# A change to a kernel

A Trainium2 kernel in raw Bass. Each change is traced through the code before it is run; then its result is given, and at the end why.

## The inputs

From the reference program:

~~~python
D_MODEL = 1024
BATCH = 1
SEQ = 512
DEPTH = 1
DEC_BATCH = 8
DEC_SEQ = 1
PAST_LEN = 1024
PAGE_SIZE = 128
N_META = 16
NORM_EPS = 1e-6
RW_HEAD = 64
RW_DIM = D_MODEL // 2
RW_HEADS = RW_DIM // RW_HEAD
W_LORA = 64
A_LORA = 64
G_LORA = 128
RW_PROJ = 3 * RW_DIM + W_LORA + A_LORA + G_LORA
RW_LN_EPS = 64e-5
DA_DK = 64
DA_DV = 2 * DA_DK
DA_DIM = D_MODEL // 2
DA_HEADS = DA_DIM // DA_DV
DA_QK = DA_HEADS * 2 * DA_DK
DA_V = DA_HEADS * DA_DV
Q_BLOCK = 128
IN_WIDTH = RW_PROJ + 2 * DA_QK + DA_V + 2 * D_MODEL
N_KEYS = 128
N_EXPERTS = N_KEYS * N_KEYS
PEER_HEADS = 8
PEER_TOPK = 16
PEER_DQ = 256
PEER_DHALF = PEER_DQ // 2
PEER_BLOCK = 256
kernel_name = "rwkv7_diffattn_peer_hybrid_step"
F32 = jnp.float32
~~~

The reference program's inputs, by name, type and shape:

~~~text
x_prompt: float32 [1, 512, 1024]
x_sample: float32 [8, 1, 1024]
cache_k: float32 [1, 80, 128, 4, 2, 64]
cache_v: float32 [1, 80, 128, 4, 128]
state_wkv: float32 [1, 8, 8, 64, 64]
state_shift: float32 [1, 8, 1792]
page_table: int32 [8, 8]
meta: float32 [16, 1024]
norm1_g: float32 [1, 1024]
w_in: float32 [1, 1024, 5376]
rw_mu: float32 [1, 1792]
rw_w0: float32 [1, 512]
rw_w2: float32 [1, 64, 512]
rw_a0: float32 [1, 512]
rw_a2: float32 [1, 64, 512]
rw_g2: float32 [1, 128, 512]
rw_kk: float32 [1, 512]
rw_ka: float32 [1, 512]
rw_rk: float32 [1, 8, 64]
rw_ln_g: float32 [1, 512]
rw_ln_b: float32 [1, 512]
w_rw_br: float32 [1, 512, 1024]
da_qn_g: float32 [1, 64]
da_kn_g: float32 [1, 64]
da_lam: float32 [1, 4, 64]
da_subln_g: float32 [1, 128]
w_da_br: float32 [1, 512, 1024]
w_out: float32 [1, 1024, 1024]
norm2_g: float32 [1, 1024]
peer_wq: float32 [1, 1024, 2048]
peer_subkeys: float32 [1, 2, 128, 128]
peer_u: float32 [1, 16384, 1024]
peer_v: float32 [1, 16384, 1024]
~~~

## The kernel

This version passes the check below. Parts that the changes do not touch are left out, as marked.

~~~python
import math
from contextlib import ExitStack
import concourse.bass as bass
from concourse import mybir
F32 = mybir.dt.float32
F32R = mybir.dt.float32r
U32 = mybir.dt.uint32
I32 = mybir.dt.int32
ALU = mybir.AluOpType
ACT = mybir.ActivationFunctionType
AX = mybir.AxisListType
P = 128
D = 1024
KD = D // P
META, SEQ, DEC = 16, 512, 8
NP_ = META + SEQ
T = NP_ + DEC
TQ = SEQ + DEC
TT = 5
RW_HEAD, RW_DIM, RW_PROJ = 64, 512, 1792
RB = RW_DIM // P
RWT = RW_PROJ // P
C = 64
# ... lines 24 to 26 left out
HA, DV = 4, 128
PAGE, NPAGE, PAST = 128, 8, 1024
HC = 2 * HA
PH, TOPK, KEYS = 8, 16, 128
# ... lines 31 to 42 left out
class Stage:
# ... lines 44 to 50 left out
        for sem in self.sems:
            self.nc.sync.sem_clear(sem)
    def sb(self, name, shape, dt=F32):
        return self.ctx.enter_context(self.nc.sbuf_tensor(f"{self.name}_{name}", shape, dt))
    def ps(self, name, shape, dt=F32):
        return self.ctx.enter_context(self.nc.psum_tensor(f"{self.name}_{name}", shape, dt))
    def sem(self, name):
        self.sems.append(self.ctx.enter_context(self.nc.semaphore(f"{self.name}_{name}")))
        return self.sems[-1]
    def block(self):
        return self.ctx.enter_context(self.nc.Block())
class Chain:
    def __init__(self, eng, sem, i=None, per=0):
        self.eng, self.sem, self.n, self.i, self.per = eng, sem, 0, i, per
    def at(self, n):
        return n if self.i is None else self.i * self.per + n
# ... lines 67 to 73 left out
def sc(nc):
    return nc.scalar.activation
# ... lines 76 to 90 left out
        blk = s.block()
# ... lines 92 to 151 left out
        def _(act):
            act.wait_ge(dots, 2)
            sc(nc)(ls[:, :], ls[:, :], ACT.Exp).then_inc(exps, 1)
        @blk.tensor
        def _(pe):
            pe.wait_ge(params, 16 * nload)
            pe.wait_ge(made, 1)
            nc.tensor.transpose(pt[:, 0:NPAR], rows[0:NPAR, :], c["ident"][0:NPAR, 0:NPAR]).then_inc(turned, 1)
# ... lines 160 to 165 left out
        blk = s.block()
        xp, xs, me = ins["x_prompt"][0], ins["x_sample"][:, 0, :], ins["meta"]
        @blk.sync
        def _(sp):
            sp.dma_start(xt[0:META, 0, :], me).then_inc(rows, 16)
            sp.dma_start(xt[META:P, 0, :], xp[0:P - META, :]).then_inc(rows, 16)
            sp.dma_start(xt[:, 1:4, :], xp[P - META:4 * P - META, :].rearrange("(j p) d -> p j d", p=P)).then_inc(rows, 16)
            sp.dma_start(xt[0:META, 4, :], xp[4 * P - META:SEQ, :]).then_inc(rows, 16)
            sp.dma_start(xt[META:META + DEC, 4, :], xs).then_inc(rows, 16)
        @blk.tensor
        def _(pe):
            pe.wait_ge(rows, 5 * 16)
            for n in range(2 * TT):
                j, half = n // 2, n % 2
                w = min(P, T - P * j)
                if n >= 4:
                    pe.wait_ge(copied, n - 3)
                for q in range(4):
                    last = nc.tensor.transpose(pt[n % 4][:, q, 0:w], xt[0:w, j, (4 * half + q) * P:(4 * half + q + 1) * P],
                                               c["ident"][0:w, 0:w])
                last.then_inc(turned, 1)
        @blk.vector
        def _(dve):
            for n in range(2 * TT):
                j, half = n // 2, n % 2
                w = min(P, T - P * j)
                dve.wait_ge(turned, n + 1)
                nc.vector.tensor_copy(xT[:, 4 * half:4 * half + 4, j * P:j * P + w], pt[n % 4][:, :, 0:w]).then_inc(copied, 1)
def channel_norm(nc, name, c, src, x0, n, gcol, dst):
    h = n // 2
    with Stage(nc, name) as s:
# ... lines 197 to 200 left out
        blk = s.block()
        @blk.scalar
        def _(act):
            for k in range(KD):
                sc(nc)(sq[:, k, :], src[:, k, x0:x0 + n], ACT.Square).then_inc(squared, 1)
            act.wait_ge(summed, 1)
            sc(nc)(rs[:, :].rearrange("p (a b) -> p a b", a=2), ms[:, :, 0:h], ACT.Sqrt, bias=c["eps"][:, 0:1],
                   scale=1.0 / D).then_inc(rooted, 1)
        @blk.tensor
        def _(pe):
            for k in range(KD):
                pe.wait_ge(squared, k + 1)
                for a in range(2):
                    last = nc.tensor.matmul(ms[:, a, 0:h], c["ones"][:, :], sq[:, k, a * h:a * h + h],
                                            start=(k == 0), stop=(k == KD - 1))
            last.then_inc(summed, 1)
        @blk.vector
        def _(dve):
            dve.wait_ge(rooted, 1)
            nc.vector.reciprocal(rs[:, :], rs[:, :]).then_inc(inv, 1)
            dve.wait_ge(inv, 1)
            for k in range(KD):
                nc.vector.scalar_tensor_tensor(out=dst[:, k, :], in0=src[:, k, x0:x0 + n],
                                               scalar=c["par"][:, gcol + k:gcol + k + 1], in1=rs[:, :],
                                               op0=ALU.mult, op1=ALU.mult)
def linear(nc, name, w, col0, tiles, x, x0, kc, n, engine, evacuate, extra=None):
    h = n // 2
    wv = w.rearrange("(c p) n -> p c n", p=P)
    with Stage(nc, name) as s:
# ... lines 230 to 232 left out
        loaded, highs, lows, done, out = ([s.sem(f"{m}{b}") for b in range(2)] for m in ("loaded", "highs", "lows", "done", "out"))
        xhigh, xlow = s.sem("xhigh"), s.sem("xlow")
        tmp = extra(s) if extra else None
        blk = s.block()
        @blk.sync
        def _(sp):
            with sp.Fori(0, tiles // 2) as i:
                for b in range(2):
                    sp.wait_ge(lows[b], i + 1)
                    sp.dma_start(wt[b][:, :, :], wv[:, :, bass.ds(i * (2 * P) + (col0 + b * P), P)]).then_inc(loaded[b], 16)
        @blk.gpsimd
        def _(pool):
            for b in range(2):
                pool.sem_inc(lows[b], 1)
            with pool.Fori(0, tiles // 2) as i:
                for b in range(2):
                    pool.wait_ge(highs[b], i + 1)
                    nc.gpsimd.tensor_tensor(wl[b][:, :, :], wt[b][:, :, :], wh[b][:, :, :].bitcast(F32), ALU.subtract).then_inc(lows[b], 1)
# ... lines 251 to 279 left out
        def _(act):
            for k in range(kc):
                sc(nc)(xh[:, k, :], x[:, k, x0:x0 + n], ACT.Copy).then_inc(xhigh, 1)
            if engine == "scalar":
                take(act)
            else:
                split(act, lambda dst, src: sc(nc)(dst, src, ACT.Copy))
        @blk.vector
        def _(dve):
            for k in range(kc):
                dve.wait_ge(xhigh, k + 1)
                nc.vector.tensor_tensor(xl[:, k, :], x[:, k, x0:x0 + n], xh[:, k, :].bitcast(F32), ALU.subtract).then_inc(xlow, 1)
            if engine == "scalar":
                split(dve, nc.vector.tensor_copy)
            else:
                take(dve)
# ... lines 296 to 308 left out
        blk = s.block()
        z = PAD
        @blk.sync
        def _(sp):
            sp.dma_start(shr[:, :], ins["state_shift"][0]).then_inc(loaded, 16)
            sp.wait_ge(tok, 1)
            sp.dma_start(outs["shift_prompt"][0], last9[0:1, :]).then_inc(stored, 16)
            sp.dma_start(outs["shift_sample"][0], last9[1:DEC + 1, :]).then_inc(stored, 16)
            sp.wait_ge(stored, 32)
        @blk.tensor
        def _(pe):
            for m in range(RWT):
                last = nc.tensor.transpose(pb[:, m // 4, (m % 4) * P:(m % 4 + 1) * P],
                                           proj[:, m, z + NP_ - 1:z + T], c["ident"][:, :])
            last.then_inc(turned, 1)
            pe.wait_ge(loaded, 16)
            for m in range(RWT):
                last = nc.tensor.transpose(pa[:, m, :], shr[:, m * P:(m + 1) * P], c["ident"][0:DEC, 0:DEC])
            last.then_inc(turned, 1)
        @blk.scalar
        def _(act):
            act.wait_ge(turned, 1)
            sc(nc)(last9[:, :], pb[:, :, :].rearrange("p a b -> p (a b)")[:, 0:RW_PROJ], ACT.Copy).then_inc(tok, 1)
# ... lines 332 to 355 left out
        blk = s.block()
# ... lines 357 to 359 left out
        def _(sp):
            sp.dma_start(w2[0:64, :], ins["rw_w2"][0]).then_inc(loaded, 16)
            sp.dma_start(w2[64:128, :], ins["rw_a2"][0]).then_inc(loaded, 16)
            sp.dma_start(g2[:, :], ins["rw_g2"][0]).then_inc(loaded, 16)
# ... lines 364 to 437 left out
def rwkv_chunks(nc, c, proj, rw, yT, outs, scratch):
# ... lines 439 to 441 left out
    with Stage(nc, "chunk") as s:
        W = [P, RB, C]
# ... lines 444 to 449 left out
        eP, eN, eA, W0, U, S = (s.sb(n, W) for n in ("eP", "eN", "eA", "W0", "U", "S"))
        srow = W0
        at, bt, kt, rt, vc, AkT, RbT, RkT, XT, V, Bt, Kt = (
# ... lines 453 to 458 left out
        first = [0, 8, 0]
# ... lines 460 to 464 left out
        D = MASKED_ + 3 * (NL - 1) - 1
        PR = 1 + 2 * (NL - 1)
        DB, PB = 7, 4
        blk = s.block()
# ... lines 469 to 499 left out
                    nc.tensor.matmul(out[0:32, 0, 0:1], c["ones"][:, 0:32], c["ones"][:, 0:1], start=True, stop=True)
# ... lines 501 to 604 left out
        def _(sp):
            sp.wait_ge(final, 1)
            for e in range(2):
                dst = outs["wkv_prompt"][0, 0].rearrange("(m e) v k -> e v m k", e=2)
                sp.dma_start(dst[e], srow[64 * e:64 * e + 64, :, :]).then_inc(stored, 16)
            sp.wait_ge(stored, 32)
def rwkv_sample(nc, c, proj, rw, yT, ins, outs, scr):
    N = RW_HEAD
    with Stage(nc, "step") as s:
# ... lines 614 to 616 left out
        HV = N // 2
# ... lines 618 to 625 left out
        py = s.ps("py", [P, RB, DEC])
# ... lines 627 to 629 left out
        blk = s.block()
# ... lines 631 to 654 left out
        def _(act):
            sc(nc)(vt[:, 0, :, :], rw["lw"][:, :, z], ACT.Exp).then_inc(dec, 1)
            act.wait_ge(turned, 1)
            for q in range(6):
                sc(nc)(vr[:, q, :], pt[:, q, :], ACT.Copy).then_inc(rows, 1)
        @blk.tensor
        def _(pe):
            pe.wait_ge(dec, 1)
            pe.wait_ge(step, 5)
            for q in range(6):
                for m in range(RB):
                    last = nc.tensor.transpose(pt[:, q, m * P:(m + 1) * P], vt[:, q, m, :], c["ident"][:, :])
            last.then_inc(turned, 1)
            pe.wait_ge(again, 16)
            for m in range(RB):
                last = nc.tensor.transpose(py[:, m, :], yr[:, m * P:(m + 1) * P], c["ident"][0:DEC, 0:DEC])
            last.then_inc(yturn, 1)
        @blk.vector
        def _(dve):
            chain = Chain(dve, step)
            W = [P, HV, N]
# ... lines 676 to 695 left out
def rwkv_output(nc, c, rw, yT, yo):
    H = TQ // 2
    with Stage(nc, "rwout") as s:
        d = s.sb("d", [P, RB, TQ])
        sq = s.sb("sq", [P, RB, TQ])
        pm = [s.ps(f"pm{m}", [P, 2, 512]) for m in range(4)]
        mean, cent, var, root, step = s.sem("mean"), s.sem("cent"), s.sem("var"), s.sem("root"), s.sem("step")
        blk = s.block()
# ... lines 704 to 718 left out
        def _(act):
            for m in range(4):
                act.wait_ge(var, m + 1)
                sc(nc)(halves(sq[:, m, :]), pm[m][:, :, 0:H], ACT.Sqrt, bias=c["eps"][:, 1:2], scale=1.0 / RW_HEAD).then_inc(root, 1)
# ... lines 723 to 738 left out
def attention_inputs(nc, ins, c, proj, xn, v_tok, outs, vnew):
# ... lines 740 to 742 left out
    with Stage(nc, "qkv") as s:
# ... lines 744 to 746 left out
        pm = [s.ps(f"pm{n}", [P, 2, 512]) for n in range(2)]
# ... lines 748 to 751 left out
        loaded, done, out = s.sem("loaded"), s.sem("done"), s.sem("out")
        blk = s.block()
# ... lines 754 to 756 left out
        def _(act):
            for n in range(8):
                sc(nc)(sq[:, n, :], proj[:, 14 + n, z], ACT.Square).then_inc(squared, 1)
            def values(j):
                act.wait_ge(done, j + 1)
                sc(nc)(v_tok[0:tokens[j], j, :], acc[j % 2][0:tokens[j], :], ACT.Copy).then_inc(out, 1)
            for n in range(8):
                act.wait_ge(summed, n + 1)
                sc(nc)(halves(sq[:, n, :]), pm[n % 2][:, :, 0:H], ACT.Sqrt, bias=c["eps"][:, 0:1], scale=1.0 / 64).then_inc(root, 1)
# ... lines 766 to 770 left out
        def _(pe):
            def values(j):
# ... lines 773 to 779 left out
                last.then_inc(done, 1)
# ... lines 781 to 829 left out
def load_pages(eng, cache, pages, at, dst, sem):
    for pg in range(NPAGE):
        page = eng.value_load(pages[0:1, bass.ds(at + pg, 1)], min_val=0, max_val=cache.shape[0] - 1)
        eng.dma_start(dst[:, pg, :], cache[bass.ds(page, 1)].rearrange("o p x -> p (o x)")).then_inc(sem, 16)
def attend_prompt(nc, ins, c, proj, v_tok, oT, past):
    WM = NP_
    with Stage(nc, "att") as s:
        dist = s.sb("dist", [P, WM])
        S = [[s.sb(f"S{b}{e}", [P, WM]) for e in range(2)] for b in range(2)]
        A = s.sb("A", [P, WM])
# ... lines 840 to 846 left out
        blk = s.block()
# ... lines 848 to 852 left out
        def _(sp):
            sp.dma_start(past["pages"][:, :], ins["page_table"].rearrange("b n -> (b n)").unsqueeze(0)).then_inc(ptab, 16)
            sp.wait_ge(ptab, 16)
            for b in range(2):
                load_pages(sp, past["ck"], past["pages"], b * NPAGE, past["K"][b], fetched)
            sp.wait_ge(fetched, 16 * 2 * NPAGE)
        @blk.gpsimd
        def _(pool):
            nc.gpsimd.iota(dist[:, :], pattern=[[-1, WM]], base=META + 3 * P, channel_multiplier=1,
                           allow_small_or_imprecise_dtypes=True).then_inc(built, 1)
            pool.wait_ge(built, 1)
            nc.gpsimd.affine_select(out=dist[:, :], in_=dist[:, :], compare_op=ALU.is_ge, fill=MASKED, base=META + 3 * P,
                                    pattern=[[-1, WM]], channel_multiplier=1).then_inc(built, 1)
# ... lines 866 to 896 left out
        def _(act):
            def exponents(n):
                w = width(steps[n][1])
                for e in range(2):
                    act.wait_ge(biased, 2 * n + e + 1)
                    x = S[n % 2][e][:, 0:w]
                    sc(nc)(x, x, ACT.Exp, bias=st[n % 2][:, e, 0:1], accum_out=st[n % 2][:, e, 1:2]).then_inc(expd, 1)
            def result(n):
                h, i = steps[n]
                act.wait_ge(summed, n + 1)
                sc(nc)(oT[:, h, i * P:(i + 1) * P], pO[:, 0:P], ACT.Copy).then_inc(taken, 1)
            exponents(0)
            exponents(1)
            for n, (h, i) in enumerate(steps):
                act.wait_ge(turned, n + 1)
                sc(nc)(AT[:, 0:i + 1, :], pT[:, 0:i + 1, :], ACT.Copy)
                sc(nc)(AT[0:META, i + 1, :], pT[0:META, i + 1, :], ACT.Copy).then_inc(copied, 1)
# ... lines 914 to 917 left out
        def _(dve):
# ... lines 919 to 932 left out
            for n, (h, i) in enumerate(steps):
# ... lines 934 to 940 left out
                nc.vector.scalar_tensor_tensor(out=A[:, 0:w], in0=x[0][:, 0:w], scalar=q[:, 0, 2:3], in1=A[:, 0:w],
                                               op0=ALU.mult, op1=ALU.add).then_inc(mixed, 1)
                if n + 2 < len(steps):
                    bias_and_maximum(n + 2)
def attend_sample(nc, c, proj, oT, past, vnew):
    zs = PAD + NP_
    with Stage(nc, "dec") as s:
        K, V, vn, pages = (past[n] for n in ("K", "V", "vn", "pages"))
        Q = s.sb("Q", [P, DEC, 512])
        bias = s.sb("bias", [P, NPAGE, 2, HA])
# ... lines 951 to 957 left out
        at = s.sb("at", [P, NPAGE, HA])
# ... lines 959 to 971 left out
        blk = s.block()
# ... lines 973 to 980 left out
        def _(sp):
            for b in range(2):
                sp.sem_inc(kin[b], 16 * NPAGE)
            with sp.Fori(1, DEC // 2) as i:
                for b in range(2):
                    sp.wait_ge(kfree[b], i)
                    load_pages(sp, past["ck"], pages, i * (2 * NPAGE) + b * NPAGE, K[b], kin[b])
        @blk.gpsimd
        def _(pool):
# ... lines 990 to 997 left out
            with pool.Fori(0, DEC // 2) as i:
                for b in range(2):
                    pool.wait_ge(vfree[b], i + 1)
                    load_pages(pool, past["cv"], pages, i * (2 * NPAGE) + b * NPAGE, V[b], vin[b])
                    pool.dma_start(vn[b][:, :], vnew[bass.ds(i * 2 + b, 1), :]).then_inc(vin[b], 16)
        @blk.tensor
        def _(pe):
            for b in range(2):
                pe.sem_inc(vfree[b], 1)
# ... lines 1007 to 1015 left out
                last = nc.tensor.matmul(pN[0:HC, b:b + 1], qk[:, b, :, :].rearrange("p e h -> p (e h)"), c["ones"][:, 0:1],
                                        start=True, stop=True)
# ... lines 1018 to 1028 left out
            def values(i, off):
# ... lines 1030 to 1033 left out
                for pg in range(NPAGE):
                    nc.tensor.matmul(pO[:, :], at[:, pg, :], V[b][:, pg, :], start=(pg == 0), stop=False)
# ... lines 1036 to 1043 left out
            pe.sem_inc(kept, 1)
# ... lines 1045 to 1052 left out
        def _(act):
            for b in range(DEC):
                act.wait_ge(qrep, b + 1)
                sc(nc)(Q[:, b, :], pQ[b % 2][:, :], ACT.Copy).then_inc(qcop, 1)
            act.wait_ge(newc, 1)
            def lay(i, off):
                act.wait_ge(turned, i * 2 + (off + 1))
                sc(nc)(rows[:, 0:PAST], pR[:, :], ACT.Copy).then_inc(laid, 1)
                sc(nc)(rows[:, PAST:PAST + 1], new[:, bass.ds(i * 2 + off, 1)], ACT.Copy).then_inc(laid, 1)
            def exponent(i, off):
                act.wait_ge(maxed, i * 2 + (off + 1))
                sc(nc)(rows[:, :], rows[:, :], ACT.Exp, bias=st[:, 0:1], accum_out=st[:, 1:2]).then_inc(expd, 1)
            def weights(i, off):
                act.wait_ge(backt, i * 2 + (off + 1))
                sc(nc)(at[:, :, :], pA[:, :, :], ACT.Copy).then_inc(astep, 1)
                act.wait_ge(astep, i * 2 + (off + 1))
                sc(nc)(atn[:, :], pA1[:, 0:HA], ACT.Copy).then_inc(bcop, 1)
            def keep(i, off):
                b = off % 2
                act.wait_ge(summed, i * 2 + (off + 1))
                sc(nc)(orow[:, bass.ds(i * 2 + off, 1), :], pO[:, :].unsqueeze(1), ACT.Copy).then_inc(kept, 1)
                act.sem_inc(vfree[b], 1)
            def first(i, off):
# ... lines 1076 to 1085 left out
            sequences(act, first, middle, last_one)
        @blk.vector
        def _(dve):
# ... lines 1089 to 1095 left out
            for h in range(HA):
                chain(nc.vector.tensor_scalar(bias[:, :, :, h], bias[:, :, :, h], -SLOPE[h], None, ALU.mult))
            chain(nc.vector.tensor_scalar(comb[:, :], comb0[:, :], 2.0, None, ALU.is_equal))
            chain(nc.vector.tensor_scalar(comb0[:, :], comb0[:, :], 1.0, None, ALU.is_equal))
            nc.vector.scalar_tensor_tensor(out=comb0[:, :], in0=comb[:, :], scalar=c["lam"][0:HC, 1:2], in1=comb0[:, :],
                                           op0=ALU.mult, op1=ALU.add).then_inc(prods, 1)
# ... lines 1102 to 1105 left out
            def product(i, off):
                b = off % 2
                dve.wait_ge(kin[b], (i + (off // 2 + 1)) * (16 * NPAGE))
                nc.vector.tensor_tensor(K[b][:, :, :], K[b][:, :, :],
                                        Q[:, bass.ds(i * 2 + off, 1), :].to_broadcast([P, NPAGE, 512]), ALU.mult).then_inc(dstep, 1)
            def reduce(i, off, n):
                b = off % 2
                dve.wait_ge(dstep, i * 6 + n)
                nc.vector.tensor_reduce(Sc[:, :, :, :].rearrange("p g e h -> p g h e"),
                                        K[b][:, :, :].rearrange("p g (h e d) -> p g h e d", h=HA, e=2), AX.X, ALU.add).then_inc(dstep, 1)
            def bias_add(i, off, n):
                b = off % 2
                dve.wait_ge(dstep, i * 6 + n)
                dve.sem_inc(kfree[b], 1)
                nc.vector.tensor_tensor(Sc[:, :, :, :], Sc[:, :, :, :], bias[:, :, :, :], ALU.add).then_inc(sdone, 1)
# ... lines 1121 to 1123 left out
            def scale(i, off, n):
# ... lines 1125 to 1128 left out
            def first(i, off):
# ... lines 1130 to 1134 left out
            def middle(i, off):
# ... lines 1136 to 1139 left out
                scale(i, off - 1, n + 3)
                bias_add(i, off, n + 2)
            def last_one(i, off):
                maximum(i, off)
                scale(i, off, 2 + 3 + 1)
            sequences(dve, first, middle, last_one)
            dve.wait_ge(gathered, 1)
            nc.vector.tensor_copy(oT[:, :, SEQ:TQ], pN[:, 0:HA * DEC].rearrange("p (h b) -> p h b", h=HA)).then_inc(taken, 1)
def head_norm(nc, c, oT):
    H = TQ // 2
    with Stage(nc, "subln") as s:
        sq = s.sb("sq", [P, HA, TQ])
        pm = [s.ps(f"pm{h}", [P, 2, 512]) for h in range(HA)]
        squared, summed, root, step = (s.sem(n) for n in ("squared", "summed", "root", "step"))
        blk = s.block()
        g = PCOL["da_subln_g"]
        @blk.scalar
        def _(act):
            for h in range(HA):
                sc(nc)(sq[:, h, :], oT[:, h, :], ACT.Square).then_inc(squared, 1)
            for h in range(HA):
                act.wait_ge(summed, h + 1)
                sc(nc)(halves(sq[:, h, :]), pm[h][:, :, 0:H], ACT.Sqrt, bias=c["eps"][:, 0:1], scale=1.0 / DV).then_inc(root, 1)
        @blk.tensor
        def _(pe):
            for h in range(HA):
                pe.wait_ge(squared, h + 1)
                for a in range(2):
                    last = nc.tensor.matmul(pm[h][:, a, 0:H], c["ones"][:, :], sq[:, h, a * H:a * H + H], start=True, stop=True)
                last.then_inc(summed, 1)
        @blk.vector
        def _(dve):
            chain = Chain(dve, step)
            for h in range(HA):
                dve.wait_ge(root, h + 1)
                chain(nc.vector.reciprocal(sq[:, h, :], sq[:, h, :]))
                chain(nc.vector.scalar_tensor_tensor(out=oT[:, h, :], in0=oT[:, h, :], scalar=c["par"][:, g:g + 1], in1=sq[:, h, :],
                                                     op0=ALU.mult, op1=ALU.mult))
                chain(nc.vector.tensor_scalar(oT[:, h, :], oT[:, h, :], 1.0 - LAM_INIT, None, ALU.mult))
def split_columns(nc, x, hi, lo):
    with Stage(nc, "split") as s:
        cut = s.sem("cut")
        blk = s.block()
        @blk.scalar
        def _(act):
            for k in range(KD):
                sc(nc)(hi[:, k, :], x[:, k, :], ACT.Copy).then_inc(cut, 1)
        @blk.vector
        def _(dve):
            for k in range(KD):
# ... lines 1190 to 1197 stand in the diff
    wv = ins["peer_wq"][0].rearrange("(c p) n -> p c n", p=P)
    with Stage(nc, "pick") as s:
        wt = [s.sb(f"w{b}", [P, KD, P]) for b in range(2)]
        kr = s.sb("kr", [P, 2, P])
        kT = s.sb("kT", [P, 2, P])
        qT = s.sb("qT", [P, 2, TQ])
        S = [s.sb(f"S{g}", [P, TT * 2, KEYS])[0:w] for g in range(2)]
        S2 = [s.sb(f"S2{b}", [P, KEYS])[0:w] for b in range(2)]
        v = [s.sb(f"v{g}", [P, TT, 2, TOPK])[0:w] for g in range(2)]
        ix = s.sb("ix", [P, TT, 2, TOPK], U32)[0:w]
        ixf = [s.sb(f"ixf{g}", [P, TT, 2, TOPK])[0:w] for g in range(2)]
        cand = [s.sb(f"cand{g}", [P, TT, TOPK, TOPK])[0:w] for g in range(2)]
        cand2 = [s.sb(f"cand2{b}", [P, TOPK * TOPK])[0:w] for b in range(2)]
        best = s.sb("best", [P, TT, PH, TOPK])[0:w]
        ci = s.sb("ci", [P, TT, TOPK], U32)[0:w]
# ... lines 1213 to 1217 left out
        acc = s.ps("acc", [P, 4, 512])
        pS = s.ps("pS", [P, 12, KEYS])
        pk = s.ps("pk", [P, 512])
# ... lines 1221 to 1223 left out
        loaded, done, queried = ([s.sem(f"{n}{e}") for e in range(2)] for n in ("loaded", "done", "queried"))
        blk = s.block()
        NEG = -3.0e38
        @blk.sync
        def _(sp):
            sp.dma_start(kr[:, :, :], ins["peer_subkeys"][0].rearrange("c k d -> k c d")).then_inc(keys, 16)
            with sp.Fori(0, PH) as i:
                for e in range(2):
                    sp.wait_ge(done[e], i + 1)
                    sp.dma_start(wt[e][:, :, :], wv[:, :, bass.ds(i * (2 * P) + e * P, P)]).then_inc(loaded[e], 16)
        @blk.tensor
        def _(pe):
            for e in range(2):
                pe.sem_inc(done[e], 1)
# ... lines 1238 to 1242 left out
            with pe.Fori(0, PH) as i:
                for e in range(2):
# ... lines 1245 to 1250 left out
                    last.then_inc(done[e], 1)
# ... lines 1252 to 1267 left out
        def _(act):
            act.wait_ge(kturn, 1)
            sc(nc)(kT[:, :, :], pk[:, 0:2 * P].rearrange("p (e k) -> p e k", e=2), ACT.Copy).then_inc(kcop, 1)
            for e in range(2):
                act.sem_inc(queried[e], 1)
            act.sem_inc(copied, 1)
            act.sem_inc(scored, 1)
            with act.Fori(0, PH // 2) as i:
                for g in range(2):
                    act.wait_ge(scored, i * 2 + (g + 1))
                    for e in range(2):
                        act.wait_ge(done[e], i * 2 + (g + 2))
                        sc(nc)(halves3(qT[:, e:e + 1, :]), acc[:, 2 * e:2 * e + 2, 0:h2], ACT.Copy).then_inc(queried[e], 1)
                    act.wait_ge(scored, i * 2 + (g + 2))
                    act.wait_ge(halved, i * 2 + (g + 1))
                    sc(nc)(S[g][:, :, :], pS[0:w, 0:2 * TT, :], ACT.Copy).then_inc(copied, 1)
# ... lines 1284 to 1287 left out
            for q in range(3):
                sc(nc)(eT[:, q, :].rearrange("p (j t) -> p j t", j=TT), slots[:, q * TT:(q + 1) * TT, 0:w], ACT.Copy).then_inc(taken, 1)
        @blk.gpsimd
        def _(pool):
            def pairs(i, off):
                g = off % 2
                pool.wait_ge(halved, i * 2 + (off + 3))
                nc.gpsimd.tensor_tensor(cand[g][:, :, :, :], v[g][:, :, 0, :].unsqueeze(3).to_broadcast([w, TT, TOPK, TOPK]),
                                        v[g][:, :, 1, :].unsqueeze(2).to_broadcast([w, TT, TOPK, TOPK]), ALU.add).then_inc(paired, 1)
            def look(i, off):
                g = off % 2
                for e in range(2):
                    pool.wait_ge(matched, i * 4 + (off * 2 + e + 1))
                    nc.gpsimd.tensor_tensor(one[e][:, :, :, :], one[e][:, :, :, :],
                                            ixf[g][:, :, e, :].unsqueeze(2).to_broadcast([w, TT, TOPK, TOPK]),
                                            ALU.mult).then_inc(looked, 1)
            pairs(0, 0)
            with pool.Fori(0, PH // 2 - 1) as i:
# ... lines 1306 to 1312 left out
        def _(dve):
            chain = Chain(dve, step)
            dve.sem_inc(halved, 2)
# ... lines 1316 to 1335 left out
            def key_indices(h):
                for e in range(2):
                    dve.wait_ge(looked, 2 * h + e + 1)
                    chain(nc.vector.tensor_reduce(ex[:, :, e, h, :], one[e][:, :, :, :], AX.X, ALU.add))
            best_of_halves(0)
            indices(0)
            for h in range(PH):
# ... lines 1343 to 1352 left out
                           for j in js])
                chain(nc.vector.tensor_scalar(r[:, 0, :, :], ci[:, :, :], 4, None, ALU.logical_shift_right))
                chain(nc.vector.tensor_scalar(r[:, 1, :, :], ci[:, :, :], TOPK - 1, None, ALU.bitwise_and))
                chain(nc.vector.tensor_copy(rf[:, :, :, :], r[:, :, :, :]))
                iota = c["iota"][0:w, 0:TOPK].unsqueeze(1).to_broadcast([w, TT * TOPK, TOPK])
                for e in range(2):
                    pick = rf[:, e, :, :].rearrange("p j a -> p (j a)").unsqueeze(2).to_broadcast([w, TT * TOPK, TOPK])
                    nc.vector.tensor_tensor(one[e][:, :, :, :].rearrange("p j a b -> p (j a) b"), pick, iota,
                                            ALU.is_equal).then_inc(matched, 1)
            nc.vector.tensor_tensor(ex[:, :, 2, :, :], best[:, :, :, :], best[:, :, :, 0:1].to_broadcast([w, TT, PH, TOPK]),
                                    ALU.subtract).then_inc(shifted, 1)
            key_indices(PH - 1)
            dve.wait_ge(expd, 1)
            chain(nc.vector.tensor_reduce(z[:, :, :], ex[:, :, 2, :, :], AX.X, ALU.add))
            chain(nc.vector.reciprocal(z[:, :, :], z[:, :, :]))
# ... lines 1368 to 1388 stand in the diff
                sp.wait_ge(ready, n + 1)
# ... lines 1390 to 1466 stand in the diff
    uv = ins["peer_u"][0].rearrange("(a b) d -> a b d", b=KEYS)
    vv = ins["peer_v"][0].rearrange("(a b) d -> a b d", b=KEYS)
    with Stage(nc, "experts") as s:
        U = [s.sb(f"U{b}", [P, 2, D]) for b in range(2)]
        V = [s.sb(f"V{b}", [P, 2, D]) for b in range(2)]
        M = [s.sb(f"M{b}", [P, 2, TQ]) for b in range(2)]
        UH = [s.sb(f"UH{e}", [P, KD, P], F32R) for e in range(2)]
        UL = [s.sb(f"UL{e}", [P, KD, P], F32R) for e in range(2)]
        VH = [s.sb(f"VH{b}", [P, 2, D], F32R) for b in range(2)]
        VL = [s.sb(f"VL{b}", [P, 2, D], F32R) for b in range(2)]
        G = [s.sb(f"G{e}", [P, TQ]) for e in range(2)]
        GH = [s.sb(f"GH{b}", [P, 2, TQ], F32R) for b in range(2)]
        GL = [s.sb(f"GL{b}", [P, 2, TQ], F32R) for b in range(2)]
        pU = [s.ps(f"pU{a}", [P, 4, P]) for a in range(2)]
        pH = [s.ps(f"pH{a}", [P, 512]) for a in range(2)]
        pV = [s.ps(f"pV{a}", [P, 512]) for a in range(4)]
# ... lines 1483 to 1486 left out
        blk = s.block()
        class Pair:
            def __init__(self, off, i=None):
                self.off, self.i, self.b = off, i, off % 2
            def count(self, per, n):
                return per * self.off + n if self.i is None else self.i * (2 * per) + (per * self.off + n)
# ... lines 1493 to 1496 left out
        def schedule(eng, first, body, tail):
            first()
            with eng.Fori(0, NQ // 2 - 1) as i:
                for off in range(2):
                    body(Pair(off, i), Pair(off + 1, i), Pair(off + 2, i))
            tail()
        def load(sp, q):
            k = q.b
            at = bass.ds(q.count(2, 0), 2)
            if q.after(2):
                sp.wait_ge(turned, q.count(4, -4))
            sp.dma_start(U[k][:, :, :], uv[:, at, :]).then_inc(u_in[k], 16)
            if q.after(2):
                sp.wait_ge(gated, q.count(2, -2))
            sp.dma_start(M[k][:, :, :], mscr[:, at, :]).then_inc(m_in[k], 16)
            if q.after(2):
                sp.wait_ge(v_lo, q.count(1, -1))
            sp.dma_start(V[k][:, :, :], vv[:, at, :]).then_inc(v_in[k], 16)
        @blk.sync
        def _(sp):
            schedule(sp, lambda: (load(sp, Pair(0)), load(sp, Pair(1))), lambda p, q, r: load(sp, r), lambda: None)
        def turn(pe, q, st):
# ... lines 1519 to 1521 left out
            if q.after(1) or st >= 2:
                pe.wait_ge(u_lo, q.count(4, st - 1))
# ... lines 1524 to 1526 left out
        def product_u(pe, q):
            for e in range(2):
                pe.wait_ge(u_lo, q.count(4, 2 * e + 2))
                for a in range(2):
                    if q.after(1) or e:
                        pe.wait_ge(gelued, q.count(4, 2 * e + a - 1))
# ... lines 1533 to 1538 left out
        def product_v(pe, q, n):
            k, a = n // 2, n % 2
            if n == 0:
                pe.wait_ge(v_lo, q.count(1, 1))
                pe.wait_ge(g_lo, q.count(2, 2))
            pe.wait_ge(added, q.count(16, n + 1))
# ... lines 1545 to 1550 left out
        def _(pe):
            def first():
# ... lines 1553 to 1557 left out
            def body(p, q, r):
                product_u(pe, q)
                for n in range(16):
                    if n % 4 == 0:
                        turn(pe, r, n // 4)
                    product_v(pe, p, n)
# ... lines 1564 to 1568 left out
            schedule(pe, first, body, tail)
        def cut_u(act, q, st):
            e, a = st // 2, st % 2
            act.wait_ge(turned, q.count(4, st + 1))
            if q.after(1):
                act.wait_ge(hidden, q.count(4, 2 * e - 2))
            sc(nc)(UH[e][:, 4 * a:4 * a + 4, :], pU[a][:, :, :], ACT.Copy).then_inc(u_hi, 1)
        def cut_v(act, q):
            act.wait_ge(v_in[q.b], q.loads())
            if q.after(2):
                act.wait_ge(summed, q.count(16, -16))
            sc(nc)(VH[q.b][:, :, :], V[q.b][:, :, :], ACT.Copy).then_inc(v_hi, 1)
        def gelu(act, q, e):
            for a in range(2):
                act.wait_ge(hidden, q.count(4, 2 * e + a + 1))
                if q.after(1):
                    act.wait_ge(g_lo, q.count(2, e - 1))
                sc(nc)(G[e][:, a * H:(a + 1) * H], pH[a][:, 0:H], ACT.Gelu).then_inc(gelued, 1)
        def cut_g(act, q, e):
            act.wait_ge(gated, q.count(2, e + 1))
            if q.after(2):
                act.wait_ge(summed, q.count(16, -16))
            sc(nc)(GH[q.b][:, e, :], G[e][:, :], ACT.Copy).then_inc(g_hi, 1)
        @blk.scalar
        def _(act):
# ... lines 1594 to 1598 left out
            def first():
# ... lines 1600 to 1605 left out
            def body(p, q, r):
                hidden_values(q)
                cut_u(act, r, 0)
                cut_g(act, q, 1)
                for st in range(1, 4):
                    cut_u(act, r, st)
# ... lines 1612 to 1614 left out
            schedule(act, first, body, tail)
        def rest_g(pool, q, e):
            pool.wait_ge(g_hi, q.count(2, e + 1))
            nc.gpsimd.tensor_tensor(GL[q.b][:, e, :], G[e][:, :], GH[q.b][:, e, :].bitcast(F32), ALU.subtract).then_inc(g_lo, 1)
        def rest_v(pool, q):
            pool.wait_ge(v_hi, q.count(1, 1))
            nc.gpsimd.tensor_tensor(VL[q.b][:, :, :], V[q.b][:, :, :], VH[q.b][:, :, :].bitcast(F32), ALU.subtract).then_inc(v_lo, 1)
        @blk.gpsimd
        def _(pool):
            def all_of(q):
                rest_v(pool, q)
                rest_g(pool, q, 0)
                rest_g(pool, q, 1)
            schedule(pool, lambda: all_of(Pair(0)), lambda p, q, r: all_of(q), lambda: all_of(Pair(NQ - 1)))
        def rest_u(dve, q, st):
            e, a = st // 2, st % 2
            dve.wait_ge(u_hi, q.count(4, st + 1))
            nc.vector.tensor_tensor(UL[e][:, 4 * a:4 * a + 4, :], pU[a][:, :, :], UH[e][:, 4 * a:4 * a + 4, :].bitcast(F32),
                                    ALU.subtract).then_inc(u_lo, 1)
        def gate(dve, q, e):
            dve.wait_ge(m_in[q.b], q.loads())
            dve.wait_ge(gelued, q.count(4, 2 * e + 2))
            nc.vector.tensor_tensor(G[e][:, :], G[e][:, :], M[q.b][:, e, :], ALU.mult).then_inc(gated, 1)
        def add(dve, q, n):
            k, a = n // 2, n % 2
            dve.wait_ge(summed, q.count(16, n + 1))
            nc.vector.tensor_tensor(acc[:, k, a * H:(a + 1) * H], pV[n % 4][:, 0:H], acc[:, k, a * H:(a + 1) * H],
                                    ALU.add).then_inc(added, 1)
        @blk.vector
        def _(dve):
            def first():
                dve.sem_inc(added, 4)
# ... lines 1647 to 1652 left out
            def body(p, q, r):
                for e in range(2):
                    gate(dve, q, e)
                for n in range(16):
                    if n % 4 == 0:
                        rest_u(dve, r, n // 4)
                    add(dve, p, n)
# ... lines 1660 to 1671 left out
        blk = s.block()
        @blk.tensor
        def _(pe):
            for n in range(2 * TT):
                j, half = n // 2, n % 2
                w = min(P, TQ - j * P)
                if n >= 4:
                    pe.wait_ge(copied, n - 3)
                for q in range(4):
                    last = nc.tensor.transpose(pt[n % 4][0:w, q, :], acc[:, 4 * half + q, j * P:j * P + w], c["ident"][:, :])
                last.then_inc(turned, 1)
        @blk.vector
        def _(dve):
            for n in range(2 * TT):
                j, half = n // 2, n % 2
                w = min(P, TQ - j * P)
                dve.wait_ge(turned, n + 1)
                if j >= 2:
                    dve.wait_ge(stored[j % 2], 16 * (j // 2))
                nc.vector.tensor_copy(rows[j % 2][0:w, 512 * half:512 * half + 512].rearrange("p (q d) -> p q d", q=4),
                                      pt[n % 4][0:w, :, :]).then_inc(copied, 1)
        @blk.sync
        def _(sp):
            for j in range(TT):
                sp.wait_ge(copied, 2 * j + 2)
                if j < 4:
                    dst = outs["y_prompt"][0, j * P:(j + 1) * P, :]
                    sp.dma_start(dst, rows[j % 2][:, :]).then_inc(stored[j % 2], 16)
                else:
                    sp.dma_start(outs["y_sample"][:, 0, :], rows[j % 2][0:DEC, :]).then_inc(stored[j % 2], 16)
            sp.wait_ge(stored[0], 48)
            sp.wait_ge(stored[1], 32)
def hybrid_step(nc, ins, outs, scr):
    def act_copy(dst):
        return lambda eng, i, b, p, tmp: sc(nc)(halves3(dst(i * 2 + b)), p, ACT.Copy)
    with ExitStack() as whole:
# ... lines 1708 to 1717 left out
        with ExitStack() as inner:
# ... lines 1719 to 1755 left out
            def add_branch(eng, i, b, p, tmp):
# ... lines 1757 to 1759 left out
                eng.wait_ge(sem, i * 2 + b + 1)
                dst = halves3(mixed[:, bass.ds(i * 2 + b, 1), :])
                return nc.vector.tensor_tensor(dst, t[b][:, :, :], dst, ALU.add)
            linear(nc, "dabr", ins["w_da_br"][0], 0, KD, oT, 0, HA, TQ, "vector", add_branch,
                   extra=lambda s: ([s.sb(f"t{b}", [P, 2, TQ // 2]) for b in range(2)], s.sem("gated")))
# ... lines 1765 to 1769 left out
        with ExitStack() as inner:
            b = open_in(inner)
            eT = b.sb("eT", [P, 3, TQ])
# ... lines 1773 to 1808 left out
~~~

## The check

Each version is built for the chip and then run in the instruction-level simulator with its race detector on. The run must end, and the outputs must be finite and agree with the reference within bounds. A version can fail by a data race, a semaphore race, a deadlock, NaN or inf, wrong values, a read of memory that it has not written, or a refusal by the build. The simulator fills memory that was never written with NaN and refuses most reads of bytes that still belong to an earlier tile.

## Change 1, to the kernel above

~~~diff
--- before.py
+++ after.py
@@ -1190,8 +1190,8 @@
                 dve.wait_ge(cut, k + 1)
                 nc.vector.tensor_tensor(lo[:, k, :], x[:, k, :], hi[:, k, :].bitcast(F32), ALU.subtract)
 SPREAD = [(0, P + DEC), (P + DEC, P), (2 * P + DEC, P), (3 * P + DEC, P)]
-TS = 2
 TB = 8
+TH = TB // 2
 def peer_choose(nc, ins, c, xn, eT):
     w = TQ // TT
     h2 = TQ // 2
@@ -1368,21 +1368,19 @@
             nc.vector.tensor_tensor(ex[:, :, 2, :, :], ex[:, :, 2, :, :], z[:, :, :].unsqueeze(3).to_broadcast([w, TT, PH, TOPK]),
                                     ALU.mult).then_inc(chosen, 1)
 def peer_spread(nc, c, eT, mscr):
-    NG = TB // TS
+    NT = sum(w for _, w in SPREAD)
     with Stage(nc, "spread") as s:
         M = [s.sb(f"M{b}", [P, KEYS, P + DEC]) for b in range(2)]
-        et = s.sb("et", [P, 3, TB])
-        e1 = s.sb("e1", [P, 1, TB])
-        e1used = s.sb("e1used", [P, NG])
-        A = [s.sb(f"A{g}", [P, TS, KEYS]) for g in range(NG)]
-        B = [s.sb(f"B{g}", [P, TS, KEYS]) for g in range(NG)]
-        pm = [s.ps(f"pm{g}", [P, 4, KEYS])[:, 0:TS, :] for g in range(NG)]
-        far = s.sb("far", [P, TS, KEYS])
-        estep, e1step, hot, first_hot, ready, farstep, near = (
-            s.sem(n) for n in ("estep", "e1step", "hot", "first_hot", "ready", "farstep", "near"))
-        done, out = ([s.sem(f"{n}{g}") for g in range(NG)] for n in ("done", "out"))
+        A = [s.sb(f"A{b}", [P, TB, KEYS]) for b in range(2)]
+        B = [s.sb(f"B{b}", [P, TB, KEYS]) for b in range(2)]
+        count = s.ps("count", [P, 512])
+        hit = [s.ps(f"hit{h}", [P, TH, KEYS]) for h in range(2)]
+        pm = [[s.ps(f"pm{b}{h}", [P, TH, KEYS]) for h in range(2)] for b in range(2)]
+        counted, first, found, second, done, out, ready = (
+            s.sem(n) for n in ("counted", "first", "found", "second", "done", "out", "ready"))
         stored = [s.sem(f"stored{b}") for b in range(2)]
         blk = s.block()
+        W = [P, TH, KEYS]
         @blk.sync
         def _(sp):
             for n, (t0, w) in enumerate(SPREAD):
@@ -1390,77 +1388,72 @@
                 sp.dma_start(mscr[:, :, t0:t0 + w], M[n % 2][:, :, 0:w]).then_inc(stored[n % 2], 16)
             for b in range(2):
                 sp.wait_ge(stored[b], 16 * len(SPREAD[b::2]))
+        def groups(eng, body):
+            n = NT // TB
+            with eng.Fori(0, n // 2) as i:
+                for b in range(2):
+                    body(b, lambda per, k: i * (2 * per) + (b * per + k), lambda k: i * (2 * TB) + (b * TB + k))
+            if n % 2:
+                body(0, lambda per, k: (n - 1) * per + k, lambda k: (n - 1) * TB + k)
+        @blk.gpsimd
+        def _(pool):
+            for g in range(NT // TB):
+                if g >= 2:
+                    pool.wait_ge(done, 2 * g + 2)
+                for t in range(TB):
+                    last = nc.gpsimd.tensor_scalar(A[g % 2][:, t, :], c["iota"][:, :], eT[:, 0, g * TB + t:g * TB + t + 1], None, ALU.is_equal)
+                last.then_inc(first, 1)
+        @blk.vector
+        def _(dve):
+            nc.vector.tensor_copy(count[:, 0:KEYS], c["iota"][:, :]).then_inc(counted, 1)
+            dve.wait_ge(counted, 1)
+            dve.sem_inc(second, 2)
+            def body(b, upto, at):
+                for h in range(2):
+                    dve.wait_ge(second, upto(2, h + 1))
+                    nc.vector.tensor_tensor(hit[h][:, :, :], count[:, 0:KEYS].unsqueeze(1).to_broadcast(W),
+                                            eT[:, 1, bass.ds(at(h * TH), TH)].unsqueeze(2).to_broadcast(W),
+                                            ALU.is_equal).then_inc(found, 1)
+                dve.wait_ge(done, upto(2, 1))
+                for h in range(2):
+                    dve.wait_ge(found, upto(2, h + 1))
+                    nc.vector.tensor_tensor(B[b][:, h * TH:(h + 1) * TH, :], hit[h][:, :, :],
+                                            eT[:, 2, bass.ds(at(h * TH), TH)].unsqueeze(2).to_broadcast(W),
+                                            ALU.mult).then_inc(second, 1)
+            groups(dve, body)
         @blk.tensor
         def _(pe):
-            for g in range(NG):
-                pe.sem_inc(done[g], 1)
-            with pe.Fori(0, TQ // TB) as i:
-                for g in range(NG):
-                    pe.wait_ge(hot, i * NG + (g + 2))
-                    if g == 0:
-                        pe.wait_ge(near, i + 1)
-                    if g % 2:
-                        pe.wait_ge(first_hot, i * (NG // 2) + (g // 2 + 2))
-                    pe.wait_ge(out[g], i + 1)
-                    for t in range(TS):
-                        last = nc.tensor.matmul(pm[g][:, t, :], A[g][:, t, :], B[g][:, t, :], start=True, stop=True)
-                    last.then_inc(done[g], 1)
+            pe.sem_inc(done, 4)
+            def body(b, upto, at):
+                pe.wait_ge(first, upto(1, 1))
+                for h in range(2):
+                    pe.wait_ge(second, upto(2, h + 3))
+                    pe.wait_ge(out, upto(2, h + 1))
+                    for t in range(TH):
+                        last = nc.tensor.matmul(pm[b][h][:, t, :], A[b][:, h * TH + t, :], B[b][:, h * TH + t, :], start=True, stop=True)
+                    last.then_inc(done, 1)
+            groups(pe, body)
         @blk.scalar
         def _(act):
-            for g in range(NG):
-                act.sem_inc(out[g], 1)
-            keys1 = eT[:, :, :].rearrange("p q t -> p (q t)")
-            def first_matrices(i):
-                for t in range(TS):
-                    sc(nc)(far[:, t, :], c["iota"][:, :], ACT.Abs, bias=keys1[:, bass.ds(i * TB + t, 1)], scale=-1.0).then_inc(farstep, 1)
-                act.wait_ge(farstep, i * TS + TS)
-                sc(nc)(A[0][:, :, :], far[:, :, :], ACT.Relu, bias=c["ones"][:, 0:1], scale=-1.0).then_inc(near, 1)
-            first_matrices(0)
+            act.sem_inc(out, 4)
+            def evict(n, t0, b, upto, at):
+                for h in range(2):
+                    act.wait_ge(done, upto(2, h + 5))
+                    sc(nc)(M[n % 2][:, :, bass.ds(at(h * TH) - t0, TH)].rearrange("p e t -> p t e"), pm[b][h][:, :, :],
+                           ACT.Copy).then_inc(out, 1)
             for n, (t0, w) in enumerate(SPREAD):
                 if n >= 2:
                     act.wait_ge(stored[n % 2], 16 * (n // 2))
-                with act.Fori(t0 // TB, (t0 + w) // TB) as i:
-                    act.wait_ge(near, i + 1)
-                    act.wait_ge(done[0], i + 2)
-                    first_matrices(i + 1)
-                    for g in range(NG):
-                        act.wait_ge(done[g], i + 2)
-                        at = bass.ds(i * TB + (g * TS - t0), TS)
-                        sc(nc)(M[n % 2][:, :, at].rearrange("p e t -> p t e"), pm[g][:, :, :], ACT.Copy).then_inc(out[g], 1)
-                for g in range(NG):
-                    act.wait_ge(out[g], (t0 + w) // TB + 1)
+                g0, g1 = t0 // TB, (t0 + w) // TB
+                if g0 % 2:
+                    evict(n, t0, 1, lambda per, k: g0 * per + k, lambda k: g0 * TB + k)
+                with act.Fori((g0 + 1) // 2, g1 // 2) as i:
+                    for b in range(2):
+                        evict(n, t0, b, lambda per, k: i * (2 * per) + (b * per + k), lambda k: i * (2 * TB) + (b * TB + k))
+                if g1 % 2:
+                    evict(n, t0, 0, lambda per, k: (g1 - 1) * per + k, lambda k: (g1 - 1) * TB + k)
+                act.wait_ge(out, 2 * g1 + 4)
                 act.sem_inc(ready, 1)
-        @blk.gpsimd
-        def _(pool):
-            pool.sem_inc(first_hot, 1)
-            with pool.Fori(0, TQ // TB) as i:
-                pool.wait_ge(first_hot, i * (NG // 2) + 1)
-                nc.gpsimd.tensor_copy(e1[:, :, :], eT[:, 0:1, bass.ds(i * TB, TB)]).then_inc(e1step, 1)
-                for g in range(1, NG, 2):
-                    if g == 1:
-                        pool.wait_ge(e1step, i + 1)
-                    pool.wait_ge(done[g], i + 1)
-                    nc.gpsimd.tensor_tensor(e1used[:, g:g + 1], c["iota"][:, 0:1], c["iota"][:, 0:1], ALU.add)
-                    for t in range(TS):
-                        q = g * TS + t
-                        last = nc.gpsimd.tensor_scalar(A[g][:, t, :], c["iota"][:, :], e1[:, 0, q:q + 1], None, ALU.is_equal)
-                    last.then_inc(first_hot, 1)
-        @blk.vector
-        def _(dve):
-            dve.sem_inc(hot, 1)
-            with dve.Fori(0, TQ // TB) as i:
-                dve.wait_ge(hot, i * NG + 1)
-                nc.vector.tensor_copy(et[:, :, :], eT[:, :, bass.ds(i * TB, TB)]).then_inc(estep, 1)
-                dve.wait_ge(estep, i + 1)
-                for g in range(NG):
-                    dve.wait_ge(done[g], i + 1)
-                    for t in range(TS):
-                        q = g * TS + t
-                        if g % 2 == 0 and g > 0:
-                            nc.vector.tensor_scalar(A[g][:, t, :], c["iota"][:, :], et[:, 0, q:q + 1], None, ALU.is_equal)
-                        last = nc.vector.tensor_scalar(B[g][:, t, :], c["iota"][:, :], et[:, 1, q:q + 1], et[:, 2, q:q + 1],
-                                                       ALU.is_equal, ALU.mult)
-                    last.then_inc(hot, 1)
 def peer_experts(nc, ins, c, xh, xl, mscr, acc):
     H = TQ // 2
     NQ = KEYS // 2
~~~

### Trace

1. The diff, hunk by hunk.
 - Constants: `TS = 2` goes and `TH = TB // 2` = 4 comes.
 - Allocation: `et`, `e1`, `e1used`, `far` and the four-way A, B, pm go. In come A[2] and B[2] of [P,8,128], and PSUM `count`, `hit[2]`, `pm[2][2]`. Semaphores are now `counted, first, found, second, done, out, ready`, beside the unchanged `stored`.
 - `groups` is new: a loop over pairs plus an odd tail.
 - gpsimd now builds all of A, statically unrolled.
 - vector builds `hit`, then B in two halves.
 - tensor multiplies by halves into `pm[b][h]`.
 - scalar only evicts into M; its Abs/Relu work goes.

2. Shapes and banks. NT = 136 + 3·128 = 520, so there are 65 groups: 32 trips of two, then group 64 with b = 0. In PSUM, `count` is 2 KiB, each `hit` is 4·128·4 = 2048 bytes and each of four `pm` is 2048 bytes. That is seven banks of eight, with a bank to each tile.

3. SBUF. A and B together take 16384 bytes; the old A, B and `far` took 9216, plus small tiles. Growth is about 7 KiB. The resident tiles opened in `hybrid_step` are left out, so the total cannot be formed.

4. Operand legality. The first product reads `count` (PSUM) and eT (SBUF) and writes fp32 to `hit` (PSUM). The second reads `hit` (PSUM) and eT and writes B. The Trainium skill's page on PSUM allows VectorE at most one tensor input from PSUM and 4-byte writes there, and both instructions comply. gpsimd touches only A, iota and eT, all in SBUF. Matmul operands A and B are in SBUF, and each output is 128 columns.

5. First writes. `count[:, 0:KEYS]` is written before its read by `tensor_copy(...).then_inc(counted, 1)` and `dve.wait_ge(counted, 1)`. Columns past 128 are never read. For group g, eT index `at(h*TH)` is 8g + 4h; the last half reaches 516..519, inside 520.

6. Is `hit[h]` overwritten before its product has read it? The wait is `second >= 2g+h+1`, and the initial value is 2. For g = 0 it asks 1 and 2, met by the 2. For g = 1, h = 0 it asks 3, which is the product of group 0, h = 0. For g = 64, h = 1 it asks 130 = 2 + 128, the last product of group 63. The read of `hit` is ordered by `found >= 2g+h+1`. This buffer closes on both sides.

7. A. Pool waits `done >= 2g+2` for g >= 2. The initial `done` is 4, so the second half of group g−2 brings it to 4 + 2(g−2) + 2 = 2g+2. For g = 2 that is 6, group 0 entirely finished; for g = 64 it is 130, group 62 finished. PE waits `first >= g+1`. Only the last of eight gpsimd instructions increments; each core serves its own partitions in sequence, and completion needs all eight cores, so all eight writes are in.

8. B, reader side. PE waits `second >= 2g+h+3`, that is 2 plus 2g+h+1 products, so half h of group g is written. The read after write is ordered.

9. B, writer side. The DVE code has `dve.wait_ge(done, upto(2, 1))` once, before the loop that writes both halves of `B[b]`. `upto(2, 1)` is 2g+1. Is that enough for the upper half?
 - g = 0 and 1 ask 1 and 3, met by the initial 4; both slots are fresh.
 - g = 2 asks 5. `done` reaches 5 when the h = 0 matmuls of group 0 finish, and 6 when its h = 1 matmuls finish.
 - The write `B[0][:, 4:8, :]` of group 2 therefore has no wait on the value 6, while group 0's h = 1 matmuls read `B[0][:, 4 + t, :]`.
 - g = 33 asks 67; group 31's upper half ends at 68. g = 64 asks 129; group 62's upper half ends at 130.
 The wait covers the lower half and is one short for the upper.

10. Could another edge supply the missing order? Between the `done` wait and the upper write DVE waits only on `found >= 2g+2`, its own increment. The waits on `second` are DVE's own as well. DVE never waits on `out`, `first` or `ready`, so neither ACT nor pool carries PE's progress to it. The pool's wait of 2g+2 protects A alone, and no DVE wait follows from it. The next group's `done` wait, 2g+3, comes after the write. On PE the value 2g+1 is sent by the last h = 0 matmul, after which the h = 1 matmuls may still be held by `pe.wait_ge(out, ...)`. Matmuls complete in order, but the chosen value names the earlier half. Nothing orders this read and write.

11. How likely is overlap in time? PE's upper half of group g−2 has been ready to start since DVE's products of that group, a group earlier, so it usually finishes first; a slow eviction can hold it. The absence of order does not depend on that.

12. pm. PE waits `out >= 2g+h+1` with 4 initially; group g−2, half h is evicted at 4 + 2(g−2) + h + 1, the same number. ACT waits `done >= 2g+h+5`, which is 4 + 2g + h + 1. Four matmuls share a bank, each with `start=True` on disjoint columns, and none accumulates later, so cleared bits do no harm.

13. Eviction ranges. (g0, g1) is (0,17), (17,33), (33,49), (49,65). The second range evicts 17, then trips 9..15 cover 18..31, then the tail 32; the fourth ends at 64. Before `ready`, `out >= 2·g1+4` covers every eviction, and M is guarded by `stored`. No wait in this cycle asks for a value that its producers cannot reach, so no deadlock shows.

14. Weighing. The values computed are the intended one-hots, and space and operand rules show no printed fault. One gap remains: DVE's upper-half write of B from group 2 onward is unordered against PE's upper-half matmuls two groups earlier. It recurs in every later group, so the race detector should report it first, unless it judges by actual timing alone. The forecast is a data race on B.

Verdict before the run: it fails with a data race (chance of passing: 7 in 100).

### Result

The version failed with a data race.

~~~text
RaceCondition: Single-core race (core 0)
WRITE(spread_B0) without proper synchronization with prior op READ(spread_B0) which is PE instruction #5969, but this WRITE is only synchronized with PE instructions through #5968.
Prior Instruction I-8360 :  PE Matmult wait:S[spread_out]>=R[PE_tmp_8357] out=[dt.float32@spread_pm01_set:[[512, 128], [1, 128]]] in=[dt.float32@spread_B0_set+512:[[1024, 128], [1, 128]], dt.float32@spread_A0_set+512:[[1024, 128], [1, 128]]] start_tensor_calc=True stop_tensor_calc=True tile_size=(128, 128) tile_position=(0, 0) 
Current Instruction I-8274 : DVE TensorTensor out=[dt.float32@spread_B0_set+512:[[1024, 128], [1, 512]]] in=[dt.float32@spread_hit1_set:[[512, 128], [1, 512]], dt.float32@keep_eT_set:R[DVE_tmp_8279][[1560, 128], [1, 4], [0, 128]]] op=AluOpType.mult  update:S[spread_second]++1
~~~

## Trying a fix

Step 9 found it: the DVE write at `spread_B0_set+512` is group g's upper half, and PE #5969, just past the covered #5968, is the upper half's first matmul. The wait must rise to 2g+2 for h = 1; placing it inside the loop leaves the lower half's value alone.

~~~diff
--- before.py
+++ after.py
@@ -1415,6 +1415,6 @@
                                             eT[:, 1, bass.ds(at(h * TH), TH)].unsqueeze(2).to_broadcast(W),
                                             ALU.is_equal).then_inc(found, 1)
-                dve.wait_ge(done, upto(2, 1))
                 for h in range(2):
+                    dve.wait_ge(done, upto(2, h + 1))
                     dve.wait_ge(found, upto(2, h + 1))
                     nc.vector.tensor_tensor(B[b][:, h * TH:(h + 1) * TH, :], hit[h][:, :, :],
~~~

Each half of B now waits for its own reader: 2g+1 and 2g+2 mean the same half of group g-2 is multiplied. PE reaches both from products and evictions of earlier groups, so no cycle of waits arises. No tile or semaphore is added, and the largest value, 130 for g = 64, is below the final 134. The counts for `hit`, A and `pm` already match; a hidden fault in M or a left-out line is the remaining risk. Chance of passing: 88 in 100.

The patched version passed the check.

The pass confirms that the missing order on the upper half of `B[b]` was the fault and that no second one shows in this check; it was not run on a chip. The patch cures it: each half waits for its own earlier readers and for no later matmul. It gives up no part of the change; only the unordered upper-half overlap goes, while the lower half's stays.

## Why change 1 failed

The rule comes from the code: a write over a slot must be ordered after the last reads of the bytes it writes, here by a wait on a count that those readers send. Before the change each `B[g]` had its own `done[g]`, raised once per trip after all the matmuls of that slot, so the one wait `done[g]` for i + 1 covered the whole slot.

A chip is exposed too: upper matmuls held by `pe.wait_ge(out, upto(2, h + 1))` could read the new B.

The trace in hindsight. The forecast was right, for the right cause. Step 9 decided it: "The wait covers the lower half and is one short for the upper." Its numbers recount. Step 10 rightly found no other edge, but its "only" is wrong: DVE also waits there on `found >= 2g+1` for the lower half, which is its own increment too and carries nothing from PE.

Step 11 is false in "a group earlier": the products of group g−2 come two groups before those of g. Its "usually finishes first" is a guess about timing that the verdict did not use.

The result settles step 14's doubt whether the detector might judge by timing alone: it names missing synchronization. The patched version changes only the wait and passed, so the SBUF total left open in step 3 fits.

To carry over. When writes to several parts of a buffer share one wait on a reader that signals once per part, compute for each write the count after the last read of its bytes and compare it with the awaited value. Where the awaited value is lower and no other edge orders the write after that read, the write races.
